# A change to a kernel

A Trainium2 kernel in Tile for eight cores. Each change is traced through the code before it is run; then its result is given, and at the end why.

## The inputs

From the reference program:

~~~python
D_MODEL = 1024
BATCH = 1
SEQ = 1024
DEPTH = 1
HEAD_DIM = 64
NSA_HEADS = 8
NSA_KV_HEADS = 2
NSA_GROUP = NSA_HEADS // NSA_KV_HEADS
CMP_BLOCK = 32
CMP_STRIDE = 16
CMP_HIDDEN = 256
SLC_BLOCK = 64
N_SELECT = 16
WINDOW = 512
NSA_Q_BLOCK = 64
N_BRANCH = 3
CONV_CHANNELS = 256
CONV_WIDTH = 31
GLA_HEADS = 4
GLA_KEY_DIM = 128
GLA_VALUE_DIM = 256
GLA_GATE_RANK = 16
GLA_TAU = 16.0
GLA_CHUNK = 64
REL_BUCKETS = 32
REL_MAX_DIST = 128
D_FF = -(-8 * D_MODEL // (3 * 256)) * 256
PLE_DIM = 256
EPS = 1e-6
NEG = -1e30
BIG = 1e30
D_MIX = NSA_HEADS * HEAD_DIM + CONV_CHANNELS + GLA_VALUE_DIM
IN_SPLITS = (
    NSA_HEADS * HEAD_DIM,
    NSA_KV_HEADS * HEAD_DIM, NSA_KV_HEADS * HEAD_DIM,
    NSA_KV_HEADS * HEAD_DIM, NSA_KV_HEADS * HEAD_DIM,
    NSA_KV_HEADS * HEAD_DIM, NSA_KV_HEADS * HEAD_DIM,
    NSA_HEADS * N_BRANCH,
    2 * CONV_CHANNELS,
    GLA_KEY_DIM, GLA_KEY_DIM, GLA_VALUE_DIM,
    GLA_GATE_RANK,
    GLA_VALUE_DIM,
)
D_IN = sum(IN_SPLITS)
~~~

The reference program's inputs, by name, type and shape, before any split over the cores:

~~~text
x: bfloat16 [1, 1024, 1024]
p: bfloat16 [1, 1, 1024, 256]
rel_bias: bfloat16 [32, 8]
mix_norm_g: bfloat16 [1, 1024]
w_in: bfloat16 [1, 1024, 2600]
w_out: bfloat16 [1, 1024, 1024]
cmp_pos_k: bfloat16 [1, 32, 64]
cmp_w1_k: bfloat16 [1, 2048, 256]
cmp_b1_k: bfloat16 [1, 256]
cmp_w2_k: bfloat16 [1, 256, 64]
cmp_pos_v: bfloat16 [1, 32, 64]
cmp_w1_v: bfloat16 [1, 2048, 256]
cmp_b1_v: bfloat16 [1, 256]
cmp_w2_v: bfloat16 [1, 256, 64]
conv_w: bfloat16 [1, 31, 256]
conv_b: bfloat16 [1, 256]
conv_ln_g: bfloat16 [1, 256]
conv_ln_b: bfloat16 [1, 256]
gla_w_alpha: bfloat16 [1, 16, 128]
gla_b_alpha: bfloat16 [1, 128]
gla_norm_g: bfloat16 [1, 256]
ffn_norm_g: bfloat16 [1, 1024]
ffn_w_gate: bfloat16 [1, 1024, 2816]
ffn_w_up: bfloat16 [1, 1024, 2816]
ffn_w_down: bfloat16 [1, 2816, 1024]
ple_norm_g: bfloat16 [1, 1024]
ple_w_gate: bfloat16 [1, 1024, 1024]
ple_w_proj: bfloat16 [1, 256, 1024]
final_norm_g: bfloat16 [1024]
~~~

## The kernel

This version passes the check below. Lines that stand in the diff are not repeated here, as marked.

~~~python
import math
import numpy as np
import ml_dtypes
import concourse.bass as bass
import concourse.tile as tile
from concourse import mybir
BF = mybir.dt.bfloat16
F32 = mybir.dt.float32
ACT = mybir.ActivationFunctionType
OP = mybir.AluOpType
AX = mybir.AxisListType
ALL8 = ("core_a", "core_b", "hbm")
GROUPS = [list(range(8))]
EPS = 1e-6
NEG = -1e30
from contextlib import ExitStack
NW = 10
NL = 5
def input_shard_spec():
    return {
        "x": (None, ALL8, None),
        "p": (None, None, ALL8, None),
        "rel_bias": (None, ALL8),
        "cmp_w1_k": (None, None, ALL8),
        "cmp_w1_v": (None, None, ALL8),
        "cmp_b1_k": (None, ALL8),
        "cmp_b1_v": (None, ALL8),
    }
def _bucket(d):
    n = np.maximum(d, 0)
    nf = np.maximum(n, 1).astype(np.float32)
    large = 16 + (np.log(nf / np.float32(16)) / np.float32(math.log(8.0)) * np.float32(16)).astype(np.int32)
    return np.where(n < 16, n, np.minimum(large, 31))
def _consts():
    bf = ml_dtypes.bfloat16
    i = np.arange(128)
    ident = (i[:, None] == i[None, :]).astype(np.float32)
    j128 = (i[:, None] + i[None, :] == 127).astype(np.float32)
    j63 = (i[:, None] + i[None, :] == 62).astype(np.float32)
    wk = np.where(i[None, :] >= i[:, None], NEG, 0.0)
    wq = np.where(i[:, None] >= i[None, :], NEG, 0.0)
    same = (i[:, None] // 64) == (i[None, :] // 64)
    tri = (same & (i[:, None] <= i[None, :])).astype(np.float32)
    cb = np.concatenate([ident, j128, j63, wk, wq, tri], axis=1).astype(bf)
    lo = (same & (i[:, None] > i[None, :])).astype(np.float32)
    cf = np.concatenate([tri / 16.0, lo / 16.0], axis=1).astype(np.float32)
    d = np.arange(2048) - 1023
    b = _bucket(d)
    oh = np.zeros((33, 2048), np.float32)
    oh[b, np.arange(2048)] += 1.0
    oh[31, :] -= 1.0
    oh[:, d < 0] = 0.0
    oh[32, d < 0] = NEG
    ind = np.zeros((3, 2, 1024), np.float32)
    ind[0, 0] = 1.0
    ind[1, 1] = 1.0
    ind[2, 0, 0:63] = 1.0
    return cb, cf, oh.astype(bf), ind.astype(bf)
def kernel(tc, ins, outs):
    nc = tc.nc
    V, S, P, T, Y = nc.vector, nc.scalar, nc.gpsimd, nc.tensor, nc.sync
    cb_np, cf_np, oh_np, ind_np = _consts()
    cb_d = nc.inline_tensor(cb_np, name="c_bf")
    cf_d = nc.inline_tensor(cf_np, name="c_f32")
    oh_d = nc.inline_tensor(oh_np, name="c_oh")
    ind_d = nc.inline_tensor(ind_np, name="c_ind")
    w3 = ins["w_in"][0].rearrange("(k p) c -> p k c", p=128)
    out = outs[0]
    vtab = nc.dram_tensor("vtab", [2048], BF)
    es = ExitStack()
    es.enter_context(tc.manual_schedule())
    main = es.enter_context(tc.tile_pool(name="main", bufs=1))
    wk = es.enter_context(tc.tile_pool(name="wk", bufs=2))
    wts = es.enter_context(tc.tile_pool(name="wts", bufs=1))
# ... lines 75 to 84 stand in the diff
        t = wts.tile(shape, BF, tag="w", bufs=NW, name=name)
        Y.dma_start(out=t[:], in_=src)
        return t
    def colsrc(nm, c0, n):
# ... lines 89 to 94 stand in the diff
    WK, WQ, TRI = cb[:, 384:512], cb[:, 512:640], cb[:, 640:768]
    ident = cb[:, 0:128]
    def bcast(eng, nm, n, src):
# ... lines 98 to 106 stand in the diff
    C2 = wload(w3[:, :, 0:512], [128, 8, 512], "C2")
    vecs = main.tile([128, 128], BF, name="vecs")
    V.memset(vecs[:], 0.0)
    P.dma_start(out=vecs[64:126, :], in_=ins["conv_w"][0].rearrange("l (h c) -> (l h) c", h=2))
    P.dma_start(out=vecs[32:64, 0:64], in_=ins["cmp_pos_k"][0])
# ... lines 112 to 129 stand in the diff
        Y.dma_start(out=scr[gates_n[0]:gates_n[0] + 1, 0:ap.shape[-1]], in_=ap)
        gates_n[0] += 1
    mhalf = main.tile([128, 8], F32, name="mhalf")
    V.memset(mhalf[:], -0.5)
    pidv = V.partition_id()
    def rstd_of(sumsq, n, scale, w=1):
        t = wk.tile([128, w], F32, tag="rs%d" % w, bufs=4, name="rs")
        V.tensor_scalar(t[:], sumsq, scale, EPS, OP.mult, OP.add)
        r = wk.tile([128, w], F32, tag="rr%d" % w, bufs=4, name="rr")
        P.tensor_tensor(r[:], t[:], mhalf[:, 0:w], OP.pow)
        return r
    KV = at_.tile([128, 2, 8, 128], BF, name="KV")
    QK = at_.tile([128, 3, 8, 128], BF, name="QK")
    Vsw = at_.tile([128, 8, 134], BF, name="Vsw")
    HR = at_.tile([64, 8, 64], BF, name="HR")
    GA = at_.tile([128, 8, 130], F32, name="GA")
    HH = at_.tile([128, 9, 2, 32], BF, name="HH")
    RN = main.tile([128, 8, 64], BF, name="RN")
    V.memset(QK[64:128], 0.0)
    V.memset(QK[64:65, 1, :, :], 1.0)
# ... lines 150 to 155 stand in the diff
    col_cm = tc.collective(
        replica_groups=GROUPS, sems=7,
        shared_outs=[KV[:], QK[0:64], Vsw[:], HR[:], GA[:], HH[:, 1:9], RN[:]])
    col = col_cm.__enter__()
    sems = list(col.sems)
    def xch(k, o, i, acquire, **kw):
        inc = col.remote_dma_broadcast_einops(o, i, remote_sem=sems[k], **kw)
        col.wait_inc(sems[k], inc, acquire=[acquire])
    hn = wk.tile([128, 1024], BF, tag="hn", bufs=2, name="hn")
    junk = wk.tile([128, 1024], BF, tag="junk", bufs=1, name="junk")
    ss = wk.tile([128, 1], F32, tag="ss", bufs=4, name="ss")
# ... lines 167 to 174 stand in the diff
        V.tensor_tensor(o[:, 0:5, :], p_[:, 0:640].rearrange("p (a b) -> p a b", a=5),
                        gcols[:, 0:5].unsqueeze(2).to_broadcast([128, 5, 128]), OP.mult)
        for k in range(5, 8):
            S.activation(o[:, k, :], p_[:, k * 128:(k + 1) * 128], ACT.Copy, scale=gcols[:, k:k + 1])
        return o
    pt = bank(BF, name="pt_vecA")
    T.transpose(pt[:, 0:128], vecA[:], ident)
    colA = main.tile([128, 8], F32, name="colA")
    V.tensor_copy(colA[:], pt[:, 0:8])
    xT = transp(hn, colA[:], "xT")
    pt = bank(BF, name="pt_vec")
    T.transpose(pt[:, 0:128], vecs[:], ident)
    cols = main.tile([128, 128], F32, name="cols")
    V.tensor_copy(cols[:], pt[:, 0:128])
    posT = main.tile([128, 32], BF, name="posT")
    V.tensor_copy(posT[:], cols[:, 32:64])
    C3 = wts.tile([128, 8, 512], BF, tag="w", bufs=NW, name="C3")
# ... lines 192 to 207 stand in the diff
        for h in range(2):
            mm(pv[0:1, h * 512:h * 512 + 512], rel[:], oh[:, c * 1024 + h * 512:c * 1024 + h * 512 + 512], True, True)
        if c == 0:
            S.copy(vrow[:, c * 1024:(c + 1) * 1024], pv[0:1, :])
        else:
            V.tensor_copy(vrow[:, c * 1024:(c + 1) * 1024], pv[0:1, :])
    S.dma_start(out=vtab[:].rearrange("(a b) -> a b", a=1), in_=vrow[:])
    HT = at_.tile([128, 256], BF, name="HT")
    HC = at_.tile([128, 1024], BF, name="HC")
    vt = vtab[:]
    V.memset(HC[:], 0.0)
    Y.dma_start(out=HT[:], in_=bass.AP(tensor=vt.tensor, offset=896, ap=[[1, 128], [1, 256]]))
    Y.dma_start(out=HC[0:63, :], in_=bass.AP(tensor=vt.tensor, offset=0, ap=[[16, 63], [1, 1024]]))
    cf = main.tile([128, 256], F32, name="cf")
    P.dma_start(out=cf[:], in_=cf_d[:, :])
    walpha = main.tile([16, 128], BF, name="walpha")
    P.dma_start(out=walpha[:], in_=ins["gla_w_alpha"][0])
    balpha = bcast(P, "balpha", 128, ins["gla_b_alpha"][0:1, :])
    W2 = at_.tile([64, 8, 2, 64], BF, name="W2")
    V.memset(W2[0:32, :, 1, :], 0.0)
# ... lines 228 to 234 stand in the diff
    def proj(o, w, c0):
        for k in range(8):
            mm(o, w[:, k, c0:c0 + o.shape[0]], xT[:, k, :], k == 0, k == 7)
    pk = bank(name="pkv")
    proj(pk[:, 0:128], C0, 0)
    proj(pk[:, 128:256], C0, 128)
    pkv = pk[:, 0:256].rearrange("p (a b) -> p a b", a=2)
    V.tensor_copy(skv[0:64, 0, :], pkv[0:64, 0, :])
    S.copy(skv[64:128, 1, :], pkv[64:128, 1, :])
# ... lines 244 to 250 stand in the diff
        src = pk[g * 64:g * 64 + 64, 0:256].rearrange("p (a b) -> p a b", a=2).unsqueeze(1).to_broadcast([64, 4, 2, 128])
        if g == 0:
# ... lines 253 to 259 stand in the diff
        mm(pv[:, 128:280], xT[:, k, :], C1[:, k, 256:408], k == 0, k == 7)
    eg = wk.tile([128, 24], F32, tag="eg", name="eg")
    S.activation(eg[:], pv[:, 256:280], ACT.Tanh, scale=0.5)
    for g in range(2):
        src = pv[:, 0:256].rearrange("p (t g d) -> p t g d", t=2, g=2)[:, :, g, :].unsqueeze(1).to_broadcast([128, 4, 2, 64])
        dst = sv[:, g * 4:g * 4 + 4, 0:130].rearrange("p s (t d) -> p s t d", t=2)[:, :, :, 0:64]
        if g == 0:
            S.copy(dst, src)
# ... lines 268 to 274 stand in the diff
    S.activation(sqk[:, 0:8:2, 0, :], pq3[0:64], ACT.Copy, scale=0.125)
# ... lines 276 to 296 stand in the diff
    fg, fu, fd, wpg = [None] * 6, [None] * 6, [None] * 6, [None] * 2
    def ldg(c, ld=wload):
        n = 512 if c < 5 else 256
        fg[c] = ld(colsrc("ffn_w_gate", c * 512, n), [128, 8, n], "fg%d" % c)
    def ldu(c, ld=wload):
        n = 512 if c < 5 else 256
        fu[c] = ld(colsrc("ffn_w_up", c * 512, n), [128, 8, n], "fu%d" % c)
    def ldd(c, ld=wload):
        n = 4 if c < 5 else 2
        fd[c] = ld(ins["ffn_w_down"][0].rearrange("(k p) c -> p k c", p=128)[:, c * 4:c * 4 + n, :], [128, n, 1024], "fd%d" % c)
    pb = bank(name="pbias")
    for l in range(32):
        mm(pb[0:64, 0:1], WB[:, l, :], posT[:, l:l + 1], l == 0, l == 31)
    hb = main.tile([64, 1], F32, name="hb")
    V.tensor_tensor(hb[:], pb[0:64, 0:1], cols[0:64, 0:1], OP.add)
# ... lines 312 to 318 stand in the diff
    hx = wk.tile([64, 2, 63], F32, tag="hx", name="hx")
    V.tensor_scalar(hx[:], phv, hb[:], 0.5, OP.add, OP.mult)
    he = wk.tile([64, 2, 63], F32, tag="he", name="he")
    S.activation(he[:], hx[:], ACT.Tanh)
    for g in range(2):
# ... lines 324 to 394 stand in the diff
            mm(pgr[:, 0:256], xT[:, k, :], C4[:, k, 16:272], k == 0, k == 7)
# ... lines 396 to 402 stand in the diff
        Sx = at_.tile([128, 17, 64], F32, name="Sx")
        V.memset(Sx[:, 0, :], 0.0)
        for n in range(15):
# ... lines 406 to 424 stand in the diff
        for h in range(4):
            mm(po[:, h * 64:h * 64 + 64], aT[:, h, :], gv[:, h * 64:h * 64 + 64], False, h == 3, True)
        o2 = wk.tile([128, 256], F32, tag="o2", bufs=1, name="o2")
        S.copy(o2[:], po[:, 0:256])
        osq = wk.tile([128, 256], F32, tag="osq", bufs=1, name="osq")
        V.tensor_tensor(osq[:], o2[:], o2[:], OP.mult)
        oss = main.tile([128, 4], F32, name="oss")
        V.tensor_reduce(oss[:], osq[:].rearrange("p (a b) -> p a b", a=4), AX.X, OP.add)
        orr = rstd_of(oss[:], 4, 1.0 / 64, w=4)
        V.tensor_tensor(osq[:], o2[:], grg[:], OP.mult)
        V.tensor_tensor(ygl.rearrange("p (a b) -> p a b", a=4), osq[:].rearrange("p (a b) -> p a b", a=4),
                        orr[:].unsqueeze(2).to_broadcast([128, 4, 64]), OP.mult)
    hT = main.tile([128, 2, 160], BF, name="hTc")
    def conv1():
        pc = bank(name="pconv")
        for b in range(4):
            proj(pc[:, b * 128:(b + 1) * 128], C5, b * 128)
        e = wk.tile([128, 256], F32, tag="ge", name="ce")
        S.activation(e[:], pc[:, 256:512], ACT.Tanh, scale=0.5)
        V.scalar_tensor_tensor(hT[:, :, 32:160], e[:].rearrange("p (a b) -> p a b", a=2), 1.0,
                               pc[:, 0:256].rearrange("p (a b) -> p a b", a=2), OP.add, OP.mult)
        xch(5, HH[:, 1:9], hT[:, :, 128:160], HH[:, 1:9], repeat="R p h t -> S p R h t")
        gate_on(hT[0:1, 1, 128:160])
        ldp()
        ldg(0)
        ldu(0)
        ldd(0)
        ldg(1)
        ldu(1)
    def conv2():
        V.tensor_copy(hT[:, :, 0:32], HH[:, bass.ds(pidv, 1), :, :].rearrange("p o h t -> p (o h) t"))
        pcv = bank(name="pcv")
        for h2 in range(2):
            for l in range(31):
                mm(pcv[:, h2 * 128:(h2 + 1) * 128], hT[:, h2, 2 + l:130 + l], DG[h2][:, l, :], l == 0, l == 30)
        ldd(1)
        ldg(2)
        cy = main.tile([128, 256], F32, name="cy")
        V.tensor_tensor(cy[:], pcv[:, 0:256], cvb[:], OP.add)
        bst = main.tile([128, 6], F32, name="bst")
        V.bn_stats(bst[:], cy[:])
        mv = main.tile([128, 2], F32, name="mv")
        V.bn_aggr(mv[:], bst[:])
        cr = rstd_of(mv[:, 1:2], 1, 1.0)
        G["cv"] = (cy, mv, cr)
# ... lines 470 to 494 stand in the diff
            mm(pk[0:64, 0:63], W2[:, r, 0, :], HR[:, r, 0:63], r == 0, r == 7)
        for r in range(8):
            mm(pk[0:63, 64:128], HR[:, r, 0:63], W2[:, r, 1, :], r == 0, r == 7)
        V.tensor_copy(kca[0:64, 0:63], pk[0:64, 0:63])
        S.copy(Vc[0:63, 0:64], pk[0:63, 64:128])
    def cmp_max():
        pc = bank(name="pc1")
        for i in range(8):
# ... lines 503 to 580 stand in the diff
        V.tensor_scalar(dn[:], pair[:, :, :, 64:65].rearrange("p a b c -> p a (b c)"), 1e-30, None, OP.max)
        V.reciprocal(dn[:], dn[:])
        V.tensor_tensor(dn[:], dn[:], gate[:, i0:i0 + 2, :], OP.mult)
        t0 = at_.tile([128, 2, 3, 64], F32, tag="t0", bufs=2, name="t0")
        V.tensor_tensor(t0[:], pair[:, :, :, 0:64], dn[:].unsqueeze(3).to_broadcast([128, 2, 3, 64]), OP.mult)
        t1 = at_.tile([128, 2, 64], F32, tag="t1", bufs=2, name="t1")
        V.tensor_tensor(t1[:], t0[:, :, 0, :], t0[:, :, 1, :], OP.add)
        V.tensor_tensor(sn[:, i0:i0 + 2, :], t1[:], t0[:, :, 2, :], OP.add)
    def ple_proj():
        ptp = bank(BF, n=1024, name="ptp")
        for k in range(2):
            T.transpose(ptp[:, k * 128:(k + 1) * 128], pown[:, k * 128:(k + 1) * 128], ident)
        pT_ = wk.tile([128, 256], BF, tag="pT_", bufs=1, name="pT_")
        V.tensor_copy(pT_[:], ptp[:, 0:256])
        for c in range(2):
            pb2 = bank(name="ppp")
            for k in range(2):
                mm(pb2[:], pT_[:, k * 128:(k + 1) * 128], wpp[0][:, k, c * 512:(c + 1) * 512], k == 0, k == 1)
            S.activation(pph[:, c * 512:(c + 1) * 512], pb2[:], ACT.Copy, scale=0.5)
    pph = main.tile([128, 1024], BF, name="pph")
    yT = main.tile([128, 8, 128], BF, name="yT")
    x1p = wk.tile([128, 1024], F32, tag="xf", bufs=3, name="x1p")
    def wout_a():
        pty = bank(BF, n=1024, name="pty")
        for k in range(4):
            T.transpose(pty[:, k * 128:(k + 1) * 128], ysm[:, k * 128:(k + 1) * 128], ident)
        V.tensor_copy(yT[:, 4:8, :], pty[:, 0:512].rearrange("p (a b) -> p a b", a=4))
        for c in range(2):
            px = bank(name="pxa")
# ... lines 610 to 636 stand in the diff
    at_cm.__exit__(None, None, None)
    late = es.enter_context(tc.tile_pool(name="late", bufs=1, reuse_waits="tile"))
    def lload(src, shape, name):
        t = late.tile(shape, BF, tag="l", bufs=NL, name=name)
        Y.dma_start(out=t[:], in_=src)
        return t
    gate_on(RN[0:1, 7, :])
    ldu(2, lload)
    ldd(2, lload)
    ldg(3, lload)
    ldu(3, lload)
    ldd(3, lload)
    ldg(4)
    ldu(4)
    ldd(4)
    ldg(5)
    ldu(5)
    ldd(5)
# ... lines 655 to 661 stand in the diff
    V.tensor_copy(yT[:, 0:4, :], pty[:, 0:512].rearrange("p (a b) -> p a b", a=4))
    px = big("px1")
    for c in range(2):
        for k in range(4):
            mm(px[:, c * 512:(c + 1) * 512], yT[:, k, :], wo[c][:, k, :], k == 0, k == 3)
    x1 = wk.tile([128, 1024], F32, tag="xf", bufs=3, name="x1")
    V.tensor_tensor(x1[:], px[:], x1p[:], OP.add)
    def norm(xin, name, scale=True):
        junk = wk.tile([128, 1024], BF, tag="junk", bufs=1, name="junk2")
        ss = wk.tile([128, 1], F32, tag="ss", bufs=4, name="ss2")
        S.activation(junk[:], xin[:], ACT.Square, accum_out=ss[:])
        r = rstd_of(ss[:], 1, 1.0 / 1024)
        o = wk.tile([128, 1024], BF, tag="hn", bufs=2, name=name)
        if not scale:
            return o, r
        V.tensor_scalar(o[:], xin[:], r[:], None, OP.mult)
# ... lines 678 to 684 stand in the diff
        for wt, o in ((fg[c], 0), (fu[c], 512)):
            for f in range(nb):
                for k in range(8):
                    mm(pgu[:, o + f * 128:o + (f + 1) * 128], wt[:, k, f * 128:(f + 1) * 128], h1T[:, k, :], k == 0, k == 7)
        sg = wk.tile([128, 512], BF, tag="sg", bufs=2, name="sg")
        S.activation(sg[:, 0:nb * 128], pgu[:, 0:nb * 128], ACT.Silu)
        at = wk.tile([128, 512], BF, tag="at", bufs=2, name="at")
        V.tensor_tensor(at[:, 0:nb * 128], pgu[:, 512:512 + nb * 128], sg[:, 0:nb * 128], OP.mult)
        return at
    def down(c, at):
        nb = 4 if c < 5 else 2
# ... lines 696 to 702 stand in the diff
        down(c - 1, at)
        at = at2
# ... lines 705 to 711 stand in the diff
    for c in range(2):
        for k in range(8):
            mm(pgt[:, c * 512:(c + 1) * 512], h2T[:, k, :], wpg[c][:, k, :], k == 0, k == 7)
    th = wk.tile([128, 1024], F32, tag="xf", bufs=3, name="th")
    S.activation(th[:], pgt[:], ACT.Tanh, scale=0.5)
    x3 = wk.tile([128, 1024], F32, tag="xf", bufs=3, name="x3")
    V.scalar_tensor_tensor(th[:], th[:], 1.0, pph[:], OP.add, OP.mult)
    V.tensor_tensor(x3[:], th[:], x2[:], OP.add)
    fin, fr = norm(x3, "fin", False)
    ov = out[0].rearrange("(r p) f -> p r f", r=8)
    for c in range(2):
        sl = slice(c * 512, c * 512 + 512)
        V.scalar_tensor_tensor(fin[:, sl], x3[:, sl], fr[:], fing[:, sl], OP.mult, OP.mult)
        inc = col.remote_dma_broadcast_einops(evr[c][:], fin[:, sl], remote_sem=sems[c], repeat="R p f -> S p R f")
        col.wait_inc(sems[c], inc, acquire=[evr[c][:]])
    for c in range(2):
        Y.dma_start(out=ov[:, :, c * 512:c * 512 + 512], in_=evr[c][:])
    es.close()
~~~

## The check

Each version is built for the chip and then run in the instruction-level simulator with its race detector on. The run must end, and the outputs must be finite and agree with the reference within bounds. A version can fail by a data race, a semaphore race, a deadlock, NaN or inf, wrong values, a read of memory that it has not written, or a refusal by the build. The simulator fills memory that was never written with NaN and refuses most reads of bytes that still belong to an earlier tile. Tile gives a tile its slot at its first write; tiles of one tag take their slots in the order in which the code first writes them, while other ready work may be reordered; a deadlock over slots is found when the kernel is built. The race detector takes semaphore waits and drains, with what follows from them, as order. Queue order serves between TensorE's matmuls and transposes, except in the row-tile case below; on another engine it does not order a compute instruction's write after an earlier compute instruction's read, whatever the distance. It also counts as data races, when nothing orders them, two engines on one PSUM bank and 32-partition quadrant, reads included; two matmuls from different row tiles of one tiling mode into one bank and quadrant; and two Pool instructions in which different Q7 cores both read or both write the same 16 partitions, the cores being counted from each operand's start partition. A wait on an engine's compute instruction covers its earlier compute instructions. Most reads of SBUF or PSUM bytes last written under another tensor's name are refused, padding included.

## Change 1, to the kernel above

~~~diff
--- before.py
+++ after.py
@@ -75,10 +75,10 @@
     ps = es.enter_context(tc.tile_pool(name="ps", bufs=2, space=bass.MemoryType.PSUM))
     at_cm = tc.tile_pool(name="attn", bufs=1)
     at_ = at_cm.__enter__()
-    def bank(dt=F32, n=512, name=None):
-        return ps.tile([128, n], dt, tag="bk", bufs=2, name=name or "pst")
+    def bank(dt=F32, n=512, name=None, tag="bk"):
+        return ps.tile([128, n], dt, tag=tag, bufs=2 if tag == "p2" else 1, name=name or "pst")
     def big(name):
-        return ps.tile([128, 1024], F32, tag="bb", bufs=3, name=name)
+        return ps.tile([128, 1024], F32, tag="bb", bufs=2, name=name)
     def mm(o, l, r, st, sp, skip=False):
         T.matmul(o, l, r, start=st, stop=sp, skip_group_check=skip)
     def wload(src, shape, name):
@@ -89,6 +89,9 @@
         return ins[nm][0].rearrange("(k p) c -> p k c", p=128)[:, :, c0:c0 + n]
     xown = main.tile([128, 1024], BF, name="xown")
     Y.dma_start(out=xown[:], in_=ins["x"][0])
+    vecA = main.tile([128, 128], BF, name="vecA")
+    V.memset(vecA[:], 0.0)
+    S.dma_start(out=vecA[0:8, :], in_=ins["mix_norm_g"][0].rearrange("(a b) -> a b", b=128))
     cb = main.tile([128, 768], BF, name="cb")
     S.dma_start(out=cb[:], in_=cb_d[:, :])
     ident, J128, J63 = cb[:, 0:128], cb[:, 128:256], cb[:, 256:384]
@@ -98,9 +101,6 @@
         t = main.tile([128, n], BF, name="bc_" + nm)
         eng.dma_start(out=t[:], in_=src.to_broadcast([128, n]))
         return t
-    vecA = main.tile([128, 128], BF, name="vecA")
-    V.memset(vecA[:], 0.0)
-    S.dma_start(out=vecA[0:8, :], in_=ins["mix_norm_g"][0].rearrange("(a b) -> a b", b=128))
     sqk = wts.tile([64, 8, 3, 128], BF, tag="w", bufs=NW, name="sqk")
     C0 = wload(w3[:, :, 512:896], [128, 8, 384], "C0")
     C1 = wload(w3[:, :, 896:1304], [128, 8, 408], "C1")
@@ -112,18 +112,6 @@
     P.dma_start(out=vecs[32:64, 64:128], in_=ins["cmp_pos_v"][0])
     P.dma_start(out=vecs[0:1, 0:32], in_=ins["cmp_b1_k"][0:1, :])
     P.dma_start(out=vecs[0:1, 32:64], in_=ins["cmp_b1_v"][0:1, :])
-    P.dma_start(out=vecs[8:16, :], in_=ins["ffn_norm_g"][0].rearrange("(a b) -> a b", b=128))
-    P.dma_start(out=vecs[16:24, :], in_=ins["ple_norm_g"][0].rearrange("(a b) -> a b", b=128))
-    rel = main.tile([33, 1], BF, name="rel")
-    V.memset(rel[:], 1.0)
-    P.dma_start(out=rel[0:32, :], in_=ins["rel_bias"][:, :])
-    oh = wk.tile([33, 2048], BF, tag="xf", bufs=3, name="oh")
-    P.dma_start(out=oh[:], in_=oh_d[:, :])
-    WB = at_.tile([128, 32, 64], BF, name="WB")
-    V.memset(WB[0:64, :, 32:64], 0.0)
-    V.memset(WB[64:128, :, 0:32], 0.0)
-    P.dma_start(out=WB[0:64, :, 0:32], in_=ins["cmp_w1_k"][0].rearrange("(l d) h -> d l h", d=64))
-    P.dma_start(out=WB[64:128, :, 32:64], in_=ins["cmp_w1_v"][0].rearrange("(l d) h -> d l h", d=64))
     scr = nc.dram_tensor("scr", [8, 64], BF)
     gates_n = [0]
     def gate_on(ap):
@@ -150,6 +138,21 @@
     V.memset(QK[64:66, 2, :, :], 1.0)
     V.memset(QK[64:65, 2, :, :], 0.0)
     V.memset(HH[:, 0, :, :], 0.0)
+    Z = at_.tile([128, 8, 128], BF, name="Z")
+    Zc = at_.tile([128, 2, 128], BF, name="Zc")
+    Vc = at_.tile([128, 65], BF, name="Vc")
+    zero = at_.tile([128, 390], BF, name="zero")
+    gvz = at_.tile([128, 2, 256], BF, name="gvz")
+    qtz = at_.tile([128, 4, 128], BF, name="qtz")
+    Sz = at_.tile([128, 2, 256], BF, name="Sz")
+    V.memset(Z[:], 0.0)
+    V.memset(Zc[:], 0.0)
+    V.memset(Vc[:], 0.0)
+    V.memset(Vc[0:63, 64:65], 1.0)
+    V.memset(zero[:], 0.0)
+    V.memset(gvz[:], 0.0)
+    V.memset(qtz[:], 0.0)
+    V.memset(Sz[:], 0.0)
     kca = at_.tile([128, 128], BF, name="kca")
     V.memset(kca[:], 0.0)
     V.memset(kca[96:97, 0:63], 1.0)
@@ -167,8 +170,20 @@
     S.activation(junk[:], xown[:], ACT.Square, accum_out=ss[:])
     r0 = rstd_of(ss[:], 1, 1.0 / 1024)
     V.tensor_scalar(hn[:], xown[:], r0[:], None, OP.mult)
+    P.dma_start(out=vecs[8:16, :], in_=ins["ffn_norm_g"][0].rearrange("(a b) -> a b", b=128))
+    P.dma_start(out=vecs[16:24, :], in_=ins["ple_norm_g"][0].rearrange("(a b) -> a b", b=128))
+    rel = main.tile([33, 1], BF, name="rel")
+    V.memset(rel[:], 1.0)
+    P.dma_start(out=rel[0:32, :], in_=ins["rel_bias"][:, :])
+    oh = wk.tile([33, 2048], BF, tag="xf", bufs=3, name="oh")
+    P.dma_start(out=oh[:], in_=oh_d[:, :])
+    WB = at_.tile([128, 32, 64], BF, name="WB")
+    V.memset(WB[0:64, :, 32:64], 0.0)
+    V.memset(WB[64:128, :, 0:32], 0.0)
+    P.dma_start(out=WB[0:64, :, 0:32], in_=ins["cmp_w1_k"][0].rearrange("(l d) h -> d l h", d=64))
+    P.dma_start(out=WB[64:128, :, 32:64], in_=ins["cmp_w1_v"][0].rearrange("(l d) h -> d l h", d=64))
     def transp(h, gcols, name):
-        p_ = bank(BF, n=1024, name="pt_" + name)
+        p_ = bank(BF, n=1024, name="pt_" + name, tag="p2")
         for k in range(8):
             T.transpose(p_[:, k * 128:(k + 1) * 128], h[:, k * 128:(k + 1) * 128], ident)
         o = wk.tile([128, 8, 128], BF, tag="hT", bufs=2, name=name)
@@ -192,16 +207,10 @@
     C4 = wts.tile([128, 8, 272], BF, tag="w", bufs=NW, name="C4")
     C5 = wts.tile([128, 8, 512], BF, tag="w", bufs=NW, name="C5")
     DG = [wts.tile([128, 31, 128], BF, tag="w", bufs=NW, name="DG%d" % c) for c in range(2)]
-    identh = main.tile([128, 128], BF, name="identh")
-    V.tensor_scalar(identh[:], ident, 0.5, None, OP.mult)
-    identh = identh[:]
     def build_dg(a, b):
         for t in range(a, b):
             c = cols[:, 64 + (t % 31) * 2 + t // 31:65 + (t % 31) * 2 + t // 31]
-            if t < 36:
-                V.tensor_scalar(DG[t // 31][:, t % 31, :], ident, c, 0.5, OP.mult, OP.mult)
-            else:
-                S.activation(DG[t // 31][:, t % 31, :], identh, ACT.Copy, scale=c)
+            P.tensor_scalar(DG[t // 31][:, t % 31, :], ident, c, 0.5, OP.mult, OP.mult)
     vrow = wk.tile([1, 2048], BF, tag="xf", bufs=3, name="vrow")
     for c in range(2):
         pv = big("pv")
@@ -228,7 +237,6 @@
     V.memset(W2[32:64, :, 0, :], 0.0)
     P.dma_start(out=W2[0:32, :, 0, :], in_=ins["cmp_w2_k"][0].rearrange("(r j) d -> j r d", j=32))
     P.dma_start(out=W2[32:64, :, 1, :], in_=ins["cmp_w2_v"][0].rearrange("(r j) d -> j r d", j=32))
-    build_dg(0, 62)
     skv = at_.tile([128, 2, 128], BF, name="skv")
     sv = at_.tile([128, 8, 134], BF, name="sv")
     V.memset(sv[:], 1.0)
@@ -244,7 +252,7 @@
     V.tensor_copy(skv[0:64, 1, :], pkv[64:128, 0, :])
     S.copy(skv[64:128, 0, :], pkv[0:64, 1, :])
     xch(0, KV[:], skv[:], KV[:], repeat="R p g t -> S p g R t")
-    pk = bank(name="pksw")
+    pk = bank(name="pksw", tag="p2")
     proj(pk[:, 0:128], C0, 256)
     proj(pk[:, 128:256], C1, 128)
     for g in range(2):
@@ -253,7 +261,7 @@
             S.copy(sqk[:, 0:4, 1:3, :], src)
         else:
             V.tensor_copy(sqk[:, 4:8, 1:3, :], src)
-    pv = bank(name="pvsw")
+    pv = bank(name="pvsw", tag="p2")
     for k in range(8):
         mm(pv[:, 0:128], xT[:, k, :], C1[:, k, 0:128], k == 0, k == 7)
     for k in range(8):
@@ -268,7 +276,7 @@
         else:
             V.tensor_copy(dst, src)
     V.tensor_scalar(sv[:, :, 130:133], eg[:].rearrange("p (a b) -> p a b", a=8), 0.5, 0.5, OP.mult, OP.add)
-    pq = bank(name="pq")
+    pq = bank(name="pq", tag="po")
     for b in range(4):
         proj(pq[:, b * 128:(b + 1) * 128], C2, b * 128)
     pq3 = pq[:].rearrange("p (a b) -> p a b", a=4)
@@ -276,21 +284,14 @@
     V.tensor_scalar(sqk[:, 1:8:2, 0, :], pq3[64:128], 0.125, None, OP.mult)
     xch(1, QK[0:64], sqk[:], QK[0:64], rearrange="R p S b t -> S p b R t")
     xch(2, Vsw[:], sv[:], Vsw[:], rearrange="R p S f -> S p R f")
+    build_dg(0, 6)
     gate_on(sqk[0:1, 7, 0, 0:64])
     Y.dma_start(out=C3[:], in_=w3[:, :, 1816:2328])
     Y.dma_start(out=C4[:], in_=w3[:, :, 2328:2600])
-    glag = bcast(P, "glag", 256, ins["gla_norm_g"][0:1, :])
-    lng = bcast(P, "lng", 256, ins["conv_ln_g"][0:1, :])
-    lnb = bcast(P, "lnb", 256, ins["conv_ln_b"][0:1, :])
-    cvb = bcast(P, "cvb", 256, ins["conv_b"][0:1, :])
-    for t in (glag, lng, lnb):
-        V.tensor_scalar(t[:], t[:], 0.5, None, OP.mult)
     wo = [None, None]
     def ldo(c):
         wo[c] = wload(colsrc("w_out", c * 512, 512), [128, 8, 512], "wout%d" % c)
     pown = main.tile([128, 256], BF, name="pown")
-    P.dma_start(out=pown[:], in_=ins["p"][0, 0])
-    fing = bcast(P, "fing", 1024, ins["final_norm_g"].rearrange("(a b) -> a b", a=1))
     wpp = [None]
     def ldp():
         wpp[0] = wload(ins["ple_w_proj"][0].rearrange("(k p) c -> p k c", p=128), [128, 2, 1024], "wpp")
@@ -312,7 +313,7 @@
     shd = at_.tile([64, 8, 64], BF, name="shd")
     V.memset(shd[:], 0.0)
     KVf = KV[:].rearrange("p g a b -> p g (a b)")
-    ph = bank(name="phid")
+    ph = bank(name="phid", tag="p2")
     phv = ph[0:64, 0:126].rearrange("p (g n) -> p g n", g=2)
     for l in range(32):
         mm(phv, WB[:, l, :], KVf[:, :, l:l + 993:16], l == 0, l == 31)
@@ -324,71 +325,77 @@
         V.scalar_tensor_tensor(shd[:, g * 4:g * 4 + 4, 0:63], he[:, g, :].unsqueeze(1).to_broadcast([64, 4, 63]), 1.0,
                                hx[:, g, :].unsqueeze(1).to_broadcast([64, 4, 63]), OP.add, OP.mult)
     xch(3, HR[:], shd[:], HR[:], rearrange="R p S f -> S p R f")
+    glag = bcast(P, "glag", 256, ins["gla_norm_g"][0:1, :])
+    lng = bcast(P, "lng", 256, ins["conv_ln_g"][0:1, :])
+    lnb = bcast(P, "lnb", 256, ins["conv_ln_b"][0:1, :])
+    cvb = bcast(P, "cvb", 256, ins["conv_b"][0:1, :])
+    P.dma_start(out=pown[:], in_=ins["p"][0, 0])
+    fing = bcast(P, "fing", 1024, ins["final_norm_g"].rearrange("(a b) -> a b", a=1))
     gate_on(shd[0:1, 7, :])
     Y.dma_start(out=C5[:], in_=w3[:, :, 1304:1816])
     ldo(0)
     ldo(1)
-    def gla1():
+    G = {}
+    gqk = at_.tile([128, 256], F32, name="gqk")
+    gv = at_.tile([128, 256], BF, name="gv")
+    gkt = at_.tile([128, 128], F32, name="gkt")
+    la = at_.tile([128, 128], F32, name="la")
+    eb = at_.tile([128, 128], F32, name="eb")
+    enb = at_.tile([128, 128], F32, name="enb")
+    ekd = at_.tile([128, 128], F32, name="ekd")
+    kd = at_.tile([128, 128], BF, name="kd")
+    qt = at_.tile([128, 128], BF, name="qt")
+    kt = at_.tile([128, 128], BF, name="kt")
+    sg_ = at_.tile([128, 130], F32, name="sgla")
+    gaT = at_.tile([16, 128], BF, name="gaT")
+    def gla1a():
         pga = bank(name="pga")
         proj(pga[0:16, 0:128], C4, 0)
-        gaT = wk.tile([16, 128], BF, tag="gaT", bufs=1, name="gaT")
-        V.tensor_copy(gaT[:], pga[0:16, 0:128])
+        S.copy(gaT[:], pga[0:16, 0:128])
+    def gla1b():
         pfm = bank(name="pfm")
         proj(pfm[:, 0:128], C3, 0)
         proj(pfm[:, 128:256], C3, 128)
         mm(pfm[:, 256:384], gaT[:], walpha[:], True, True)
-        gqk = at_.tile([128, 256], F32, name="gqk")
+        xa = at_.tile([128, 128], F32, name="xa")
+        V.tensor_tensor(xa[:], pfm[:, 256:384], balpha[:], OP.add)
         S.copy(gqk[:], pfm[:, 0:256])
-        xa = wk.tile([128, 128], F32, tag="xa", bufs=1, name="xa")
-        V.tensor_tensor(xa[:], pfm[:, 256:384], balpha[:], OP.add)
-        ab = wk.tile([128, 128], F32, tag="ab", bufs=1, name="ab")
+        ab = at_.tile([128, 128], F32, name="ab")
         V.scalar_tensor_tensor(ab[:], xa[:], -1.0, xa[:], OP.mult, OP.min)
         S.activation(ab[:], ab[:], ACT.Exp)
         S.activation(ab[:], ab[:], ACT.Ln, bias=1.0)
-        la = wk.tile([128, 128], F32, tag="la", bufs=1, name="la")
         V.scalar_tensor_tensor(la[:], xa[:], 0.0, ab[:], OP.min, OP.subtract)
+    def gla1c():
         ptk = bank(name="ptk")
         for k in range(8):
             mm(ptk[:, 0:384], xT[:, k, :], C3[:, k, 128:512], k == 0, k == 7)
-        gv = at_.tile([128, 256], BF, name="gv")
         S.copy(gv[:], ptk[:, 128:384])
-        gvz = at_.tile([128, 2, 256], BF, name="gvz")
-        P.memset(gvz[:], 0.0)
-        V.tensor_copy(gvz[0:64, 0, :], ptk[0:64, 128:384])
-        V.tensor_copy(gvz[64:128, 1, :], ptk[64:128, 128:384])
-        gkt = wk.tile([128, 128], F32, tag="gkt", bufs=1, name="gkt")
         S.copy(gkt[:], ptk[:, 0:128])
+        V.tensor_copy(gvz[0:64, 0, :], gv[0:64, :])
+        V.tensor_copy(gvz[64:128, 1, :], gv[64:128, :])
+    def gla1d():
         pcu = bank(name="pcu")
         mm(pcu[:, 0:128], la[:], cf[:, 0:128], True, True)
         mm(pcu[:, 128:256], cf[:, 128:256], la[:], True, True)
-        eb = at_.tile([128, 128], F32, name="eb")
-        enb = wk.tile([128, 128], F32, tag="enb", bufs=1, name="enb")
-        ekd = wk.tile([128, 128], F32, tag="ekd", bufs=1, name="ekd")
         S.activation(ekd[:], pcu[:, 128:256], ACT.Exp)
         S.activation(eb[:], pcu[:, 0:128], ACT.Exp)
         S.activation(enb[:], pcu[:, 0:128], ACT.Exp, scale=-1.0)
-        kd = at_.tile([128, 128], BF, name="kd")
         V.tensor_tensor(kd[:], gkt[:], ekd[:], OP.mult)
+    def gla1e():
         pU = bank(name="pU")
         mm(pU[:], kd[:], gvz[:].rearrange("p a b -> p (a b)"), True, True)
-        sg_ = at_.tile([128, 130], F32, name="sgla")
         pUv = pU[:].rearrange("p (c f) -> p c f", c=2)
         for h in range(4):
             r = slice(h * 32, h * 32 + 32)
-            V.tensor_copy(sg_[r, 0:128].rearrange("p (c f) -> p c f", c=2), pUv[r, :, h * 64:h * 64 + 64])
+            S.copy(sg_[r, 0:128].rearrange("p (c f) -> p c f", c=2), pUv[r, :, h * 64:h * 64 + 64])
         V.tensor_copy(sg_[:, 128:130], eb[:, 63:128:64])
         xch(4, GA[:], sg_[:], GA[:], repeat="R p f -> S p R f")
-        qt = at_.tile([128, 128], BF, name="qt")
-        kt = at_.tile([128, 128], BF, name="kt")
+        build_dg(50, 62)
         V.scalar_tensor_tensor(qt[:], gqk[:, 0:128], 32.0 ** -0.5, eb[:], OP.mult, OP.mult)
         V.tensor_tensor(kt[:], gqk[:, 128:256], enb[:], OP.mult)
-        qtz = at_.tile([128, 4, 128], BF, name="qtz")
-        P.memset(qtz[:], 0.0)
         for h in range(4):
             V.tensor_copy(qtz[h * 32:h * 32 + 32, h, :], qt[h * 32:h * 32 + 32, :])
-        return gv, qt, kt, qtz
     grg = main.tile([128, 256], F32, name="grg")
-    G = {}
     def gla_gate():
         pgr = bank(name="pgr")
         for k in range(8):
@@ -396,7 +403,7 @@
         e = wk.tile([128, 256], F32, tag="ge", name="ge")
         S.activation(e[:], pgr[:, 0:256], ACT.Tanh, scale=0.5)
         V.scalar_tensor_tensor(e[:], e[:], 1.0, pgr[:, 0:256], OP.add, OP.mult)
-        V.tensor_tensor(grg[:], e[:], glag[:], OP.mult)
+        V.scalar_tensor_tensor(grg[:], e[:], 0.5, glag[:], OP.mult, OP.mult)
     ysm = main.tile([128, 512], BF, name="ysm")
     ycv, ygl = ysm[:, 0:256], ysm[:, 256:512]
     def gla_scan():
@@ -406,19 +413,15 @@
             c = n % 2
             V.scalar_tensor_tensor(Sx[:, n + 1, :], Sx[:, n, :], GA[:, n // 2, 128 + c:129 + c],
                                    GA[:, n // 2, c * 64:c * 64 + 64], OP.mult, OP.add)
-        Sz = at_.tile([128, 2, 256], BF, name="Sz")
-        V.memset(Sz[:], 0.0)
         for h in range(4):
             r = slice(h * 32, h * 32 + 32)
             V.tensor_copy(Sz[r, :, h * 64:h * 64 + 64], Sx[r, bass.ds(pidv * 2, 2), :])
-        G["Sz"] = Sz
-    def gla2():
-        gv, qt, kt, qtz = G["t"]
-        Sz = G["Sz"]
+    aT = at_.tile([128, 4, 128], BF, name="aT")
+    def gla2a():
         pa = bank(name="pa")
         mm(pa[:], kt[:], qtz[:].rearrange("p a b -> p (a b)"), True, True)
-        aT = at_.tile([128, 4, 128], BF, name="aT")
         V.tensor_tensor(aT[:], pa[:].rearrange("p (a b) -> p a b", a=4), TRI.unsqueeze(1).to_broadcast([128, 4, 128]), OP.mult)
+    def gla2b():
         po = bank(name="pogla")
         for c in range(2):
             mm(po[c * 64:c * 64 + 64, 0:256], qt[:, c * 64:c * 64 + 64], Sz[:, c, :], True, False, True)
@@ -470,25 +473,15 @@
     def conv3():
         cy, mv, cr = G["cv"]
         V.tensor_scalar(cy[:], cy[:], mv[:, 0:1], cr[:], OP.subtract, OP.mult)
-        V.tensor_tensor(cy[:], cy[:], lng[:], OP.mult)
-        V.tensor_tensor(cy[:], cy[:], lnb[:], OP.add)
+        V.scalar_tensor_tensor(cy[:], cy[:], 0.5, lng[:], OP.mult, OP.mult)
+        V.scalar_tensor_tensor(cy[:], lnb[:], 0.5, cy[:], OP.mult, OP.add)
         e2 = wk.tile([128, 256], F32, tag="ge", name="ge2")
         S.activation(e2[:], cy[:], ACT.Tanh)
         V.scalar_tensor_tensor(ycv, e2[:], 1.0, cy[:], OP.add, OP.mult)
     gate = Vsw[:, :, 130:133]
-    Z = at_.tile([128, 9, 128], BF, name="Z")
-    Zc = at_.tile([128, 8, 128], BF, name="Zc")
-    P.memset(Z[:], 0.0)
-    P.memset(Zc[:], 0.0)
-    Vc = at_.tile([128, 65], BF, name="Vc")
-    V.memset(Vc[:], 0.0)
-    V.memset(Vc[0:63, 64:65], 1.0)
-    zero = at_.tile([128, 390], BF, name="zero")
-    V.memset(zero[:], 0.0)
     sn = main.tile([128, 8, 64], BF, name="sn")
     Q = [QK[:, b, :, :].rearrange("p a b -> p (a b)") for b in range(3)]
     qa, KA = Q[0], (None, Q[1], Q[2])
-    ec = at_.tile([128, 1024], BF, name="ec")
     def cmp_kv():
         pk = bank(name="pkc")
         for r in range(8):
@@ -503,78 +496,74 @@
             o = pc[:, i * 64:i * 64 + 63]
             mm(o, qa[:, i * 128:(i + 1) * 128], kca[:, 0:63], True, False, True)
             mm(o, HC[:, i * 128:(i + 1) * 128], J63[:, 0:63], False, True, True)
-        V.tensor_reduce(Zc[:, :, 96:97], pc[:].rearrange("p (a b) -> p a b", a=8)[:, :, 0:63], AX.X, OP.max, negate=True)
-        V.tensor_scalar(Zc[:, 0, 96:97], Zc[:, 0, 96:97], 1e20, None, OP.min)
-    def cmp_exp():
-        pz = big("pzc")
-        for i in range(8):
-            mm(pz[:, i * 128:(i + 1) * 128], Zc[:, i, :], ident, True, True, True)
-        V.tensor_copy(qa[96:97, :], pz[96:97, :])
-        pt2 = big("pt2")
-        for h in range(2):
-            mm(pt2[:, h * 512:h * 512 + 512], kca[:], qa[:, h * 512:h * 512 + 512], True, False)
-            mm(pt2[:, h * 512:h * 512 + 512], J63, HC[:, h * 512:h * 512 + 512], False, True)
-        S.activation(ec[:], pt2[:], ACT.Exp)
-    def pass1(i):
+        pcv_ = pc[:].rearrange("p (a b) -> p a b", a=8)
+        V.tensor_reduce(Z[:, 0:6, 96:97], pcv_[:, 0:6, 0:63], AX.X, OP.max, negate=True)
+        V.tensor_reduce(Zc[:, :, 96:97], pcv_[:, 6:8, 0:63], AX.X, OP.max, negate=True)
+        V.tensor_scalar(Z[:, 0, 96:97], Z[:, 0, 96:97], 1e20, None, OP.min)
+    def cmp_row():
+        pz = bank(name="pzc")
+        for a in range(2):
+            mm(pz[:, a * 128:a * 128 + 128], Zc[:, a, :], ident, True, True, True)
+        V.tensor_copy(qa[96:97, 768:1024], pz[96:97, 0:256])
+    def pass1(i, br):
         qi = qa[:, i * 128:(i + 1) * 128]
-        for br in (1, 2):
-            ka = KA[br]
-            j0 = 0 if br == 1 else max(0, i - 4)
-            n = (i + 1 - j0) * 128
-            pq = big("pq")
-            for b0 in range(0, n, 512):
-                b1 = min(n, b0 + 512)
-                adds = []
-                for j in range(j0, i + 1):
-                    o = (j - j0) * 128
-                    if b0 <= o < b1:
-                        if j == i:
-                            adds.append((o, HT[:, 0:128], J128))
-                        elif j == i - 1:
-                            adds.append((o, HT[:, 128:256], J128))
-                        elif br == 2 and j == i - 4:
-                            adds.append((o, ident, WQ))
-                mm(pq[:, b0:b1], qi, ka[:, j0 * 128 + b0:j0 * 128 + b1], True, not adds, True)
-                for t, (o, l, r) in enumerate(adds):
-                    mm(pq[:, o:o + 128], l, r, False, t == len(adds) - 1, True)
-            V.tensor_reduce(Z[:, i, 63 + br:64 + br], pq[:, 0:n], AX.X, OP.max, negate=True)
+        ka = KA[br]
+        j0 = 0 if br == 1 else max(0, i - 4)
+        n = (i + 1 - j0) * 128
+        pq = big("pq")
+        for b0 in range(0, n, 512):
+            b1 = min(n, b0 + 512)
+            adds = []
+            for j in range(j0, i + 1):
+                o = (j - j0) * 128
+                if b0 <= o < b1:
+                    if j == i:
+                        adds.append((o, HT[:, 0:128], J128))
+                    elif j == i - 1:
+                        adds.append((o, HT[:, 128:256], J128))
+                    elif br == 2 and j == i - 4:
+                        adds.append((o, ident, WQ))
+            mm(pq[:, b0:b1], qi, ka[:, j0 * 128 + b0:j0 * 128 + b1], True, not adds, True)
+            for t, (o, l, r) in enumerate(adds):
+                mm(pq[:, o:o + 128], l, r, False, t == len(adds) - 1, True)
+        V.tensor_reduce(Z[:, i, 63 + br:64 + br], pq[:, 0:n], AX.X, OP.max, negate=True)
     opair = [None]
     def maxrow(i):
         pz = bank(name="pz")
         mm(pz[:, 0:128], Z[:, i, :], ident, True, True)
-        V.tensor_copy(qa[64:66, i * 128:(i + 1) * 128], pz[64:66, 0:128])
-    def pass2(i, first):
+        hi = 66 if i > 5 else 97
+        V.tensor_copy(qa[64:hi, i * 128:(i + 1) * 128], pz[64:hi, 0:128])
+    def blocks(i):
+        bl = [(1, j) for j in range(i + 1)] + [(2, j) for j in range(max(0, i - 4), i + 1)]
+        return bl + [(0, 0)]
+    def chunk(i, bl, ex, c):
         qi = qa[:, i * 128:(i + 1) * 128]
-        exs = []
-        for br in (1, 2):
-            ka = KA[br]
-            j0 = 0 if br == 1 else max(0, i - 4)
-            nj = i + 1 - j0
-            pT = big("pT")
-            for j in range(j0, i + 1):
-                o = pT[:, (j - j0) * 128:(j - j0 + 1) * 128]
-                add = None
+        part = bl[c * 4:c * 4 + 4]
+        pT = bank(name="pT", tag="p2")
+        for t, (br, j) in enumerate(part):
+            o = pT[:, t * 128:(t + 1) * 128]
+            add = None
+            if br == 0:
+                add = (J63, HC[:, i * 128:(i + 1) * 128])
+                mm(o, kca[:], qi, True, False, True)
+            else:
                 if j == i:
                     add = (J128, HT[:, 0:128])
                 elif j == i - 1:
                     add = (J128, HT[:, 128:256])
                 elif br == 2 and j == i - 4:
                     add = (ident, WK)
-                mm(o, ka[:, j * 128:(j + 1) * 128], qi, True, add is None, True)
-                if add:
-                    mm(o, add[0], add[1], False, True, True)
-            ex = at_.tile([128, 1024], BF, tag="ex", bufs=3, name="ex")
-            S.activation(ex[:, 0:nj * 128], pT[:, 0:nj * 128], ACT.Exp)
-            exs.append((ex, j0))
-        return exs
-    def pv(i, exs, a):
-        po = opair[0][:, a * 195:a * 195 + 195]
-        mm(po[:, 0:65], ec[:, i * 128:(i + 1) * 128], Vc[:], False, False, True)
-        for br in (1, 2):
-            ex, j0 = exs[br - 1]
-            for j in range(j0, i + 1):
-                mm(po[:, br * 65:br * 65 + 65], ex[:, (j - j0) * 128:(j - j0 + 1) * 128],
-                   Vsw[:, j, (br - 1) * 65:br * 65], False, br == 2 and j == i, True)
+                mm(o, KA[br][:, j * 128:(j + 1) * 128], qi, True, add is None, True)
+            if add:
+                mm(o, add[0], add[1], False, True, True)
+        n = len(part) * 128
+        S.activation(ex[:, c * 512:c * 512 + n], pT[:, 0:n], ACT.Exp)
+    def pvc(i, bl, ex, c):
+        po = opair[0][:, (i % 2) * 195:(i % 2) * 195 + 195]
+        for t in range(c * 4, min(len(bl), c * 4 + 4)):
+            br, j = bl[t]
+            rhs = Vc[:] if br == 0 else Vsw[:, j, (br - 1) * 65:br * 65]
+            mm(po[:, br * 65:br * 65 + 65], ex[:, t * 128:(t + 1) * 128], rhs, False, br == 0, True)
     def combine(i0):
         pair = opair[0][:, 0:390].rearrange("p (a b c) -> p a b c", a=2, b=3)
         dn = wk.tile([128, 2, 3], F32, tag="dn", name="dn")
@@ -610,27 +599,47 @@
             for k in range(4, 8):
                 mm(px[:], yT[:, k, :], wo[c][:, k, :], k == 4, k == 7)
             V.tensor_tensor(x1p[:, c * 512:(c + 1) * 512], px[:], xown[:, c * 512:(c + 1) * 512], OP.add)
-    order = [7, 6, 5, 4, 3, 2, 1, 0]
-    pass1(7)
-    cmp_kv()
-    cmp_max()
-    G["t"] = gla1()
-    cmp_exp()
+    fills = {
+        (7, 0): [gla1a], (7, 1): [cmp_kv], (7, 2): [cmp_max], (7, 3): [cmp_row],
+        (6, 0): [gla1b], (6, 1): [gla1c], (6, 2): [gla1d], (6, 3): [conv1],
+        (5, 0): [gla1e], (5, 1): [gla_gate], (5, 2): [gla2a],
+        (4, 0): [conv2], (4, 1): [gla_scan], (4, 2): [conv3],
+        (3, 0): [gla2b], (3, 1): [ple_proj],
+        (2, 0): [wout_a],
+    }
+    pass1(7, 1)
+    pass1(7, 2)
+    for f in fills[(7, 0)]:
+        f()
     maxrow(7)
-    fills = {0: [gla_gate, conv1], 1: [], 2: [gla_scan], 3: [conv2], 4: [gla2], 5: [conv3], 6: [ple_proj], 7: [wout_a]}
-    for n, i in enumerate(order):
-        if n + 1 < 8:
-            pass1(order[n + 1])
-        exs = pass2(i, n == 0)
-        for f in fills.get(n, []):
-            f()
-        if n % 2 == 0:
-            opair[0] = bank(name="po")
-            mm(opair[0][:, 0:390], ident, zero[:], True, False, True)
-        if n + 1 < 8:
-            maxrow(order[n + 1])
-        pv(i, exs, i % 2)
-        if n % 2 == 1:
+    pend = []
+    for i in range(7, -1, -1):
+        bl = blocks(i)
+        ex = at_.tile([128, 14 * 128], BF, tag="ex", bufs=2, name="ex")
+        nch = (len(bl) + 3) // 4
+        for c in range(max(nch, 2)):
+            if c < nch:
+                if c == nch - 1 and i == 7:
+                    for f in fills[(7, 3)]:
+                        f()
+                chunk(i, bl, ex, c)
+            if c < 2 and i > 0:
+                pass1(i - 1, c + 1)
+            for f in fills.get((i, c), []):
+                if not (i == 7 and c in (0, 3)):
+                    f()
+            if c == 0 and i % 2 == 1:
+                if pend:
+                    pend.pop()()
+                opair[0] = bank(name="po", tag="po")
+                mm(opair[0][:, 0:390], ident, zero[:], True, False, True)
+            if c > 0 and c - 1 < nch:
+                pvc(i, bl, ex, c - 1)
+        if i > 0:
+            maxrow(i - 1)
+        for c in range(max(nch, 2) - 1, nch):
+            pvc(i, bl, ex, c)
+        if i % 2 == 0:
             combine(i)
     xch(6, RN[:], sn[:], RN[:], rearrange="R p S f -> S p R f")
     col_cm.__exit__(None, None, None)
@@ -655,7 +664,7 @@
     for c in range(2):
         wpg[c] = wload(colsrc("ple_w_gate", c * 512, 512), [128, 8, 512], "wpg%d" % c)
     evr = [wts.tile([128, 8, 512], BF, tag="w", bufs=NW, name="evr%d" % c) for c in range(2)]
-    pty = bank(BF, n=1024, name="pty2")
+    pty = bank(BF, n=1024, name="pty2", tag="p2")
     RNf = RN[:].rearrange("p a b -> p (a b)")
     for k in range(4):
         T.transpose(pty[:, k * 128:(k + 1) * 128], RNf[:, k * 128:(k + 1) * 128], ident)
@@ -678,7 +687,7 @@
         return o
     h1 = norm(x1, "h1")
     h1T = transp(h1, cols[:, 8:16], "h1T")
-    pd = big("pdown")
+    pd = [bank(name="pd0", tag="po"), bank(name="pd1", tag="bk")]
     def gateup(c):
         nb = 4 if c < 5 else 2
         pgu = big("pgu")
@@ -696,7 +705,7 @@
         for f in range(nb):
             kk = c * 4 + f
             for hf in range(2):
-                mm(pd[:, hf * 512:(hf + 1) * 512], at[:, f * 128:(f + 1) * 128], fd[c][:, f, hf * 512:(hf + 1) * 512], kk == 0, kk == 21)
+                mm(pd[hf][:], at[:, f * 128:(f + 1) * 128], fd[c][:, f, hf * 512:(hf + 1) * 512], kk == 0, kk == 21)
     at = gateup(0)
     for c in range(1, 7):
         at2 = gateup(c) if c < 6 else None
@@ -705,7 +714,8 @@
     col = es.enter_context(tc.collective(replica_groups=GROUPS, sems=2, shared_outs=[evr[0][:], evr[1][:]]))
     sems = list(col.sems)
     x2 = wk.tile([128, 1024], F32, tag="xf", bufs=3, name="x2")
-    V.tensor_tensor(x2[:], pd[:], x1[:], OP.add)
+    for hf in range(2):
+        V.tensor_tensor(x2[:, hf * 512:hf * 512 + 512], pd[hf][:], x1[:, hf * 512:hf * 512 + 512], OP.add)
     h2 = norm(x2, "h2")
     h2T = transp(h2, cols[:, 16:24], "h2T")
     pgt = big("pgt")
~~~

### Trace

1. Hunks in order.
 - `bank` gains `tag`; `big` goes from 3 to 2 buffers.
 - vecA moves up. The vecs norm rows, `rel`, `oh` and `WB` move below the first norm.
 - `Z`, `Zc`, `Vc`, `zero`, `gvz`, `qtz`, `Sz` are made and cleared early on Vector.
 - `transp`, `pksw`, `pvsw`, `phid`, `pty2` take tag `p2`; `pq` takes `po`.
 - `identh` goes; `build_dg` becomes Pool only. `build_dg(0, 62)` is removed; `build_dg(0, 6)` and `build_dg(50, 62)` are added.
 - The broadcasts `glag`, `lng`, `lnb`, `cvb` and `fing` move after `xch(3...)`, and the 0.5 scaling moves into uses.
 - `gla1` splits into five parts, `gla2` into two.
 - `cmp_exp` becomes `cmp_row`. The attention pass becomes `blocks`, `chunk`, `pvc` and a `fills` table.
 - `pd` becomes two one-bank tiles.

2. PSUM space. `p2` has 2 banks, `bk` 1, `po` 1, and `bb` has 2 tiles of 4096 bytes, which is 4 banks. The sum is 8, the Trainium skill's count per partition. A BF tile of 1024 columns is 2048 bytes, one bank. It fits.

3. SBUF space. `ec` and three `ex` took 2048 + 6144 bytes; two `ex` of 3584 take 7168. `Z` and `Zc` shrink by 1792. The GLA temporaries (about 3.3 KiB) move from `wk` to `at_`, and `identh` disappears. The total falls.

4. Is each softmax row written before use? `pass1(i, br)` puts the negated maximum in `Z[:, i, 64]` or `Z[:, i, 65]`; `maxrow(i)` copies rows 64:66 for i of 6 and 7, and 64:97 for i up to 5. Columns 66 to 95 of Z are zero from `V.memset(Z[:], 0.0)`. `cmp_max` fills column 96 of Z for tiles 0 to 5 and of Zc for 6 and 7. It runs at (7, 2), before `maxrow(6)` and before any row 96 is written, so `kca` row 96 multiplies zeros there. `cmp_row` then writes `qa[96:97, 768:1024]` just before chunk 3 of i = 7. That chunk holds blocks 12 and 13, the latter being (0, 0), the only one needing row 96. The order is right.

5. Loop trips. i = 7: 8 + 5 + 1 = 14 blocks, 4 chunks; `pvc` 0, 1, 2 inside the loop and 3 after it. i = 3: 4 + 4 + 1 = 9 blocks, 3 chunks, the last with one block. i = 0: 3 blocks, 1 chunk; the c = 1 trip calls `pvc(..., 0)` and the trailing range(1, 1) is empty. The fill keys (6, 3), (5, 2), (4, 2), (3, 1) and (2, 0) are all reached. `po` is opened at odd i, c = 0, zeroed over 390 columns, and read by `combine` at the next even i. `pend` stays empty and does nothing.

6. `pd[0]` holds `po` and `pd[1]` holds `bk` through the FFN. Between them and the x2 add, `gateup` asks only for `bb`; `transp` for h2T uses `p2` and comes later. No tag cycle shows.

7. The 0.5 factors. `grg` takes 0.5 in its `scalar_tensor_tensor`; `conv3` uses 0.5 on `lng` and on `lnb`. These equal the removed in-place scaling.

8. Does `build_dg` still write all of DG? For t it writes `DG[t // 31][:, t % 31, :]`. The old call ran t = 0..61, that is 31 taps in each tile. Now `build_dg(0, 6)` writes DG[0] taps 0 to 5, and `build_dg(50, 62)` in `gla1e` writes t = 50..61, DG[1] taps 19 to 30. Is t = 6..49 written elsewhere? The printed kernel and the diff together cover the remaining lines: `gla1a` to `gla1d`, `conv1`, `cmp_kv`, `cmp_max`, `cmp_row`, `gla_gate` and the `fills` lists name no other `build_dg`. Nothing else writes DG. So DG[0] taps 6 to 30 (25 blocks) and DG[1] taps 0 to 18 (19 blocks) have no writer.

9. Who reads them? `conv2` at (4, 0) runs `mm(pcv[:, h2 * 128:(h2 + 1) * 128], hT[:, h2, 2 + l:130 + l], DG[h2][:, l, :], l == 0, l == 30)` for every l of 0..30. First trip: h2 = 0, l = 0, written. At l = 6 it reads columns 768 to 895 of DG[0], which have no writer. At h2 = 1, l = 0 it reads DG[1] tap 0, also without one.

10. What do those bytes hold? Tag `w` has 10 slots. First writes run C0, C1, C2, sqk, DG[0], C3, C4, C5, wout0, wout1: ten tiles on fresh slots. So DG[0] taps 6 to 30 are memory never written, NaN in the simulator. DG[1] is first written only in `gla1e`, after wpp, fg0, fu0, fd0, fg1 and fu1 from `conv1`. Those six take the slots of sqk, C0, C1, C2, C3 and C5. DG[1] must therefore take C4's slot, and its taps 0 to 18 lie at bytes 0 to 4863, over C4's 4352 bytes of old weights.

11. Does that slot wait close a cycle, making a deadlock met at build? C4's last reader is `gla_gate` at (5, 1), on TensorE, later in the code than the Pool write of DG[1]. Between them TensorE needs PSUM tiles released by Scalar and Vector; the steps printed there (`pvc`, `pass1(4, ...)`, `chunk(5, 1)`) await no Pool result issued after `build_dg(50, 62)`. `xch(4, ...)` precedes it. `gla_gate` asks for no `w` tile. So Pool waits, TensorE goes on, C4 is released. No cycle appears on the printed lines, though the margin is thin.

12. Is the Pool `tensor_scalar` legal? Its operands `ident`, `c` and DG all lie in SBUF, which suits an engine that the Trainium skill bars from PSUM. Every operand starts at partition 0, so each core keeps its own partitions.

13. Weighing. The missing taps are certain on every schedule: no order of instructions writes t = 6..49. The read of DG[0] tap 6 comes first, in memory never written; the read of DG[1] tap 0 follows, over another tile's bytes. The NaN into `pcv` would be a consequence of the first read, so a report of NaN is the nearest rival. A slot deadlock at build is the second rival and is judged unlikely. The forecast is a failure by reading DG blocks that nothing wrote.

Verdict before the run: it reads memory that it has not written, or goes out of bounds (chance of passing: 3 in 100).

### Result

The version read memory that it had not written, or went out of bounds.

~~~text
concourse.bass_interp.WorkerFailure: Worker process crashed during simulation: 4 (exit code 1), 6 (exit code 1)
Worker 4 raised RuntimeError: Attempt to read data for sbuf tensor DG0_217 (id: 45) accessed memory that's uninitialized
(The other workers' errors are in this exception's `raised`, and on stderr.)
~~~

## Trying a fix

Steps 8 and 9 found it: DG0_217 is DG[0], read by `conv2` with taps 6 to 30 unwritten; workers 4 and 6 crashed, and only worker 4's error is printed. A repair must build t = 6..49 before `conv2`, on Pool, with DG[1] claimed before C5.

~~~diff
--- before.py
+++ after.py
@@ -332,4 +332,5 @@
     P.dma_start(out=pown[:], in_=ins["p"][0, 0])
     fing = bcast(P, "fing", 1024, ins["final_norm_g"].rearrange("(a b) -> a b", a=1))
+    build_dg(6, 50)
     gate_on(shd[0:1, 7, :])
     Y.dma_start(out=C5[:], in_=w3[:, :, 1304:1816])
~~~

The three calls now cover t = 0..61 once each, all before `conv2`. DG[1] is first written before C5, so it takes a fresh slot and wout1 becomes the eleventh `w` tile, on an early weight's slot. The last load of `conv1`, fu1, may then wait for C4 until `gla_gate`, which needs nothing behind that load. A race or value fault in the rewritten attention, hidden by the crash, is the larger risk. Chance of passing: 82 in 100.

The patched version passed the check.

The pass confirms that writing t = 6..49 ahead of `conv2` cures the fault; the patched version was not run on a chip. "with DG[1] claimed before C5" is no requirement: by the slot count, part of the range could also stand in `conv1` before `ldp()`, where early slots are free. Nor is "on Pool" one: the kernel before the change built the taps on Vector and Scalar. The patch keeps the split and the Pool building, but puts 44 blocks in one place, and wout1 loses its fresh slot.

## Why change 1 failed

The deciding rule is the check's own: a plain matmul's read of memory that nothing has written is refused. Before the change, the one call `build_dg(0, 62)` ahead of `conv2` wrote every tap that the loop reads.

A chip would be harmed too (not run): by the code, 44 of the 62 tap matrices would hold whatever lay in SBUF, and the result reaches the output through `cy` and `ycv`.

The trace in hindsight. The forecast was right, and step 8 decided it.

One side detail is false. Step 11 lists "`pvc`" among the steps between the Pool write and `gla_gate`. In the trip i = 5, c = 0 the line `if c > 0` skips it, and at c = 1 the call follows the fills. What stands between is the zeroing matmul into `po`, `chunk(5, 1)` and `pass1(4, 2)`; `pass1(4, 1)` is issued before `gla1e`.

The result settles the rival of a deadlock at build: a program ran. Step 10's choice of C4's slot for DG[1] is inference that neither run tests, since the patched version first writes DG[1] before C5.

To carry over. When a change splits one table-filling call such as `build_dg(0, 62)` into ranged pieces spread over the code, add up the ranges and compare them with every index the reader's loop takes, before looking at schedules.
